# A change to a kernel

A Trainium2 kernel in raw Bass. Each change is traced through the code before it is run; then its result is given, and at the end why.

## The inputs

From the reference program:

~~~python
D_MODEL = 2048
BATCH = 1
SEQ = 256
DEPTH = 2
MLSTM_HEADS = 4
MLSTM_V_DIM = D_MODEL // (2 * MLSTM_HEADS)
MLSTM_QK_DIM = MLSTM_V_DIM // 2
MLSTM_CHUNK = 64
CONV_WIDTH = 4
HEAD_DIM = 64
ATTN_HEADS = D_MODEL // (2 * HEAD_DIM)
KV_HEADS = 4
WINDOW = 128
ATTN_BLOCK = WINDOW
D_FF = 4 * D_MODEL
NORM_EPS = 1e-6
N_MOD = 6
MLSTM_QK_W = MLSTM_HEADS * MLSTM_QK_DIM
MLSTM_V_W = MLSTM_HEADS * MLSTM_V_DIM
ATTN_Q_W = ATTN_HEADS * HEAD_DIM
ATTN_KV_W = KV_HEADS * HEAD_DIM
D_MIX = MLSTM_V_W + ATTN_Q_W
IN_SIZES = (MLSTM_QK_W, MLSTM_QK_W, MLSTM_V_W, MLSTM_V_W, MLSTM_HEADS, MLSTM_HEADS, ATTN_Q_W, ATTN_KV_W, ATTN_KV_W)
D_IN = sum(IN_SIZES)
N_A_LAYERS = DEPTH // 2
N_B_LAYERS = DEPTH - N_A_LAYERS
S5_WIDTH = D_MODEL
S5_GROUP = 16
S5_GROUPS = S5_WIDTH // S5_GROUP
S5_STATE = 64
DT_MIN = 1e-3
DT_MAX = 1e-1
FOX_HEAD_DIM = 128
FOX_HEADS = D_MODEL // FOX_HEAD_DIM
FOX_WIDTH = FOX_HEADS * FOX_HEAD_DIM
Q_BLOCK = 128
RMS_EPS = 1e-6
NEG_INF = -1e30
def setup_inputs(seed=0):
    out = dict(first_inputs(seed))
    for name, value in second_inputs(seed + 1).items():
        if name != "x":
            out[name + "_2"] = value
    return out
def setup_inputs(seed=0):
    import zlib
    import numpy as np
    out = dict(_drawn_inputs(seed))
    spreads = {}
    factors = {'conv_b': 8.0,
     'b_i': 8.0,
     'g_mlstm_head': 3.274,
     'norm_post_2': 3.005,
     's5_a_re_2': 8.0,
     's5_b_glu_2': 8.0,
     'kv_norm_2': 4.75}
    for name, (base, spread) in spreads.items():
        noise = np.random.default_rng([zlib.crc32(name.encode()), seed]).standard_normal(out[name].shape)
        drawn = base * np.exp(spread * noise) if base else spread * noise
        out[name] = jnp.asarray(drawn.astype(out[name].dtype))
    for name, factor in factors.items():
        out[name] = (out[name] * factor).astype(out[name].dtype)
    return out
~~~

## The kernel

This version passes the check below. Parts that the changes do not touch are left out, as marked.

~~~python
import numpy as np
from contextlib import ExitStack
import concourse.bass as bass
from concourse import mybir
F32 = mybir.dt.float32
F32R = mybir.dt.float32r
ALU = mybir.AluOpType
ACT = mybir.ActivationFunctionType
AX = mybir.AxisListType
P = 128
T = 256
KT = 16
D = 2048
BIG = -1e30
RING = 5
EPS = 1e-6
PRE_MIX, POST_MIX, PRE_MLP, POST_MLP, B_ADA, CONV_W, CONV_B, G_HEAD, G_ATT, SINK, GATE_B = (
    0, 16, 32, 48, 64, 160, 192, 200, 208, 216, 232)
PER_LAYER = 234
S5_PRE, S5_POST, S5_D, S5_BGLU, KV_G, FOX_PRE, FOX_POST, C_COL, KV_BF = (
    2 * PER_LAYER + n for n in (0, 16, 32, 48, 64, 80, 96, 112, 128))
N_PRM = 2 * PER_LAYER + 129
IDENT, NDIST, MASKT, MASKF, N_CST = 0, 128, 512, 640, 1024
SHIFT_A, SCALE_A, GATE_A, SHIFT_M, SCALE_M, GATE_M = range(6)
SLABS = [("ka", 0), ("gate", 0), ("va", 0),
         ("qa", 0), ("q", 0), ("k", 0), ("qa", 1), ("v", 0), ("v", 1), ("qa", 2), ("q", 1), ("k", 1),
         ("qa", 3), ("ka", 1), ("va", 1), ("qa", 4), ("v", 2), ("v", 3), ("qa", 5), ("q", 2), ("k", 2),
         ("qa", 6), ("v", 4), ("v", 5), ("qa", 7), ("v", 6), ("q", 3), ("k", 3), ("v", 7)]
SLABS += [("os", v) for v in range(8)]
AT_SLAB = {s: n for n, s in enumerate(SLABS)}
V_ORDER = {s: c for c, s in enumerate(s for s in SLABS if s[0] in ("va", "v"))}
AT_S = [AT_SLAB["k", h] + 3 for h in range(4)]
AT_V = [max(AT_S[h], AT_SLAB["v", 2 * h + 1]) + 3 for h in range(4)]
AT_HIGH = [max(AT_SLAB["os", 2 * h + 1] + 2, AT_V[3] + 1) for h in range(4)]
AT_G = AT_SLAB["gate", 0]
N_IN, N_LAYER = 37, 37 + 16 + 128
J_IN = [0, N_LAYER]
J_OUT = [37, N_LAYER + 37]
J_MLP = [53, N_LAYER + 53]
J_U = 2 * N_LAYER
J_Z, J_GLU, J_Y2, J_KV = J_U + 16, J_U + 32, J_U + 48, J_U + 64
J_FOX = J_KV + 33
J_Y3 = J_FOX + 32
N_SLABS = J_Y3 + 16
def up_slab(l, j, n):
    return J_MLP[l] + 32 * j + n
def down_slab(l, j, n):
    return J_MLP[l] + 32 * j + 16 + n
# ... lines 49 to 54 stand in the diff
          31, 32, 33, 33, 35, 36] + list(range(37, 51)) + spread(J_MLP[0] + 3, J_MLP[0] + 110, 82)
         + [J_IN[1] + n for n in (3, 4, 10, 15, 16, 18, 19, 24, 25, 29, 30, 31, 32, 33)]
         + [J_MLP[1] + n for n in (4, 6, 8)] + spread(J_MLP[1] + 19, J_MLP[1] + 31, 13))
TILES_AFTER = {}
for _i, _j in enumerate(AFTER):
    TILES_AFTER.setdefault(_j, []).append(32 + _i)
TURNS = [J_OUT[0], down_slab(0, 3, 0), J_OUT[1], down_slab(1, 3, 0), J_Y2, J_Y3]
SIDE = 3
IN_DIRECT = [18, 21, 24, 27, 30]
DIRECT = (list(range(RAMP)) + IN_DIRECT + [s + 16 + r for s in TURNS[:-1] for r in range(SIDE)]
          + [J_FOX, J_FOX + 1])
SPLIT = {j: j + 1 for j in range(RAMP + 1, N_SLABS - 1) if j + 1 not in DIRECT and (j not in DIRECT or j in IN_DIRECT)}
SPLIT[J_FOX - 1], SPLIT[J_FOX] = J_FOX + 2, J_FOX + 3
del SPLIT[J_FOX + 2]
GROUPS = [slice(0, 1), slice(1, 2), slice(2, 4), slice(4, 8), slice(8, 12), slice(12, 16)]
POS, TILE_POS, OUT_POS, LOADS = {}, {}, [], []
def _slab_next(j):
    POS[j] = len(LOADS)
    LOADS.append(("slab", j))
def _tile_next(t):
    TILE_POS[t] = len(LOADS)
    LOADS.append(("tile", t))
for _k in range(16):
    _tile_next(_k)
    _tile_next(16 + _k)
for _j in range(RAMP, N_SLABS):
    _slab_next(_j)
    for _t in TILES_AFTER.get(_j, []):
        _tile_next(_t)
    if _j == J_GLU + 1:
        for _c in range(8):
            OUT_POS.append(len(LOADS))
            LOADS.append(("out", _c))
FREE_AT, _n = [], 0
for _kind, _j in LOADS:
    _n += _kind == "tile" or _kind == "slab" and _j not in DIRECT
    FREE_AT.append(_n)
BANK_OF = [j if j < RAMP else j % 3 for j in range(N_SLABS)]
HI_AT, _n = [], 0
for _j in range(N_SLABS):
    _n += _j not in DIRECT
    HI_AT.append(_n)
PLACE_OF = [-1 if j in DIRECT else HI_AT[j] % 2 for j in range(N_SLABS)]
def before(j, of):
    return max([i for i in range(max(0, j - 8), j) if of[i] == of[j]], default=-1)
class Tally:
    def __init__(self, sem):
        self.sem, self.n = sem, 0
    def up(self):
        self.n += 1
        return 1
def build(nc, d, out):
    ctx = ExitStack()
    with ctx:
        base = (nc.sbuf_base + 63) // 64 * 64
        top = nc.sbuf_usable_end
        kb = 1024
        def at(name, shape, off, dt=F32):
            return nc.alloc_sbuf_tensor_at(name, (P, *shape), dt, offset=off)
        def psum(name):
            return ctx.enter_context(nc.psum_tensor(name, [P, 512], F32))
# ... lines 116 to 123 left out
        PRM = at("prm", (N_PRM,), o); o += (4 * N_PRM + 63) // 64 * 64
        MOD = at("mod", (12, 16), o); o += 768
# ... lines 126 to 148 left out
        TACC = at("tacc", (3, T), A0)
        TS = [at(f"ts{i}", (3, T), A0 + 3 * kb * (i + 1)) for i in range(3)]
# ... lines 151 to 188 left out
        YT = [m(f"yt{i}", (T,), 90 + i) for i in range(2)]
# ... lines 190 to 215 left out
        NB = m("nb", (16,), 82)
# ... lines 217 to 237 left out
        s_free = sem("s_free")
# ... lines 239 to 241 left out
        s_cst, s_prm, s_x, s_out = sem("s_cst"), sem("s_prm"), sem("s_x"), sem("s_out")
# ... lines 243 to 247 left out
        s_xs, s_xsum, s_rx = sem("s_xs"), sem("s_xsum"), sem("s_rx")
# ... lines 249 to 272 left out
        s_pa5, s_pd5 = sem("s_pa5"), sem("s_pd5")
        s_att, s_atr, s_atk = sem("s_att"), sem("s_atr"), sem("s_atk")
        s_cz, s_cb, s_cp, s_cc = sem("s_cz"), sem("s_cb"), sem("s_cp"), sem("s_cc")
        s_bt, s_k0m, s_k0, s_kst = sem("s_bt"), sem("s_k0m"), sem("s_k0"), sem("s_kst")
        s_abl, s_aq, s_ab, s_abk = sem("s_abl"), sem("s_aq"), sem("s_ab"), sem("s_abk")
        s_pb = [sem(f"s_pb{i}") for i in range(3)]
        s_ks = sem("s_ks")
        s_xq, s_hx, s_h0 = sem("s_xq"), sem("s_hx"), sem("s_h0")
        s_x8, s_step = sem("s_x8"), sem("s_step")
        s_zt, s_yq, s_yu, s_gel = (sem(f"s_{n}") for n in ("zt", "yq", "yu", "gel"))
        s_zz, s_gt2, s_os, s_yt = sem("s_zz"), sem("s_gt2"), sem("s_os"), sem("s_yt")
        s_gg, s_gh, s_gl, s_nb = sem("s_gg"), sem("s_gh"), sem("s_gl"), sem("s_nb")
        s_fd, s_fa, s_kt, s_kd = sem("s_fd"), sem("s_fa"), sem("s_kt"), sem("s_kd")
        s_fs, s_fm, s_fx, s_fp, s_ft, s_fc, s_fv, s_fo = (
            sem(f"s_{n}") for n in ("fs", "fm", "fx", "fp", "ft", "fc", "fv", "fo"))
        s_fz, s_fg, s_fh, s_fl = (sem(f"s_{n}") for n in ("fz", "fg", "fh", "fl"))
        def bc(ap, n):
            return ap.rearrange("p (a t) -> p a t", a=1).to_broadcast([ap.shape[0], n, ap.shape[1]])
        def over_c(ap):
            return ap.rearrange("p (g c) -> p g c", c=1).to_broadcast([ap.shape[0], ap.shape[1], 16])
        def by_step(ap):
            return ap.rearrange("p (j s) -> p s j", j=4)
        def in_fours(ap):
            return ap.rearrange("p (s j) -> p s j", j=4)
        def tensor(e):
            release = {}
            def claim(b):
                if b in release:
                    e.wait_ge(release[b][0], release[b][1])
                return BK[b]
            def mm(o_, l_, r_, start, stop):
                return e.matmul(o_, l_, r_, start=start, stop=stop, skip_group_check=True)
            def tr(o_, i_):
                n = i_.shape[0]
                return e.transpose(o_, i_, ident[0:n, 0:n])
            def slab(j, x, first=None, order=range(KT)):
                e.wait_ge(s_hi, HI_AT[j])
                e.wait_ge(s_ev, max(1, before(j, BANK_OF) + 1))
                bank, w = BK[BANK_OF[j]], PLACE_OF[j]
                for q, k in enumerate(order):
                    if first:
                        first(k)
                    mm(bank[:, :], WH[w][:, k, :], x(k).rearrange("p a t -> p (a t)"), q == 0, False)
                e.wait_ge(s_free, FREE_AT[POS[j]])
                for q, k in enumerate(order):
                    last = mm(bank[:, 0:T], WL[w][:, k, :], x(k)[:, 0, :], False, q == KT - 1)
                last.then_inc(s_slab, 1)
            def hx(k):
                return HX[:, k, :, :]
            def h_chunk(i):
                def first(k):
                    if k % 4 == 0:
                        e.wait_ge(s_hh, 4 * (i + 1) + k // 4 + 1)
                        e.wait_ge(s_hl, 4 * (i + 1) + k // 4 + 1)
                return first
            def c_everywhere():
                e.wait_ge(s_one, 1)
                e.wait_ge(s_c, 16)
                for b in range(4):
                    mm(BK[4 + b][:, :], ONES[0:1, 0:128], CROW[0:1, 512 * b:512 * b + 512], True, True).then_inc(s_crow, 1)
# ... lines 333 to 343 stand in the diff
                last.then_inc(s_slab, RAMP)
                for r in range(3, RAMP):
                    release[r] = (s_ev, r + 1)
            def side(i):
                j0 = TURNS[i] + 16
                e.wait_ge(s_ev, j0)
                places = [POS[j0 + r] for r in range(SIDE)]
                for p_ in places:
                    e.wait_ge(s_raw[p_ % RING], 16 * (p_ // RING + 1))
                for q in GROUPS:
                    for r in range(SIDE):
                        for k in range(q.start, q.stop):
                            if r == 0:
                                e.wait_ge(s_xh, 16 * i + k + 1)
                            c0 = 0 if k < 8 else T
                            last = mm(BK[BANK_OF[j0 + r]][:, c0:c0 + T], RAW[places[r] % RING][:, k, :], SQ[:, k, :],
                                      k % 8 == 0, k % 8 == 7)
                        if q.stop == KT:
                            last.then_inc(s_slab, 1)
            def unsplit(j, h):
                e.wait_ge(s_ev, before(j, BANK_OF) + 1)
                e.wait_ge(s_raw[POS[j] % RING], 16 * (POS[j] // RING + 1))
                for k in range(KT):
                    c0 = 0 if k < 8 else T
                    last = mm(BK[BANK_OF[j]][:, c0:c0 + T], RAW[POS[j] % RING][:, k, :], h[:, k, :], k % 8 == 0,
                              k % 8 == 7)
                last.then_inc(s_slab, 1)
            def x_sum():
                bank = claim(3)
                for k in range(KT):
                    e.wait_ge(s_xs, k + 1)
                    last = mm(bank[:, 0:T], ONES[:, 0:128], HF[:, k, :], k == 0, k == KT - 1)
                last.then_inc(s_xsum, 1)
                release[3] = (s_rx, 1)
            def y_sums(i):
                ones = ONES[:, 0:128]
                yy = claim(3)[:, 0:T]
                e.wait_ge(s_yadd, 14 * (i + 1))
                mm(yy, ones, TACC[:, 0, :], True, False)
                if i < 5:
                    xy = claim(4)
                    mm(xy[:, :], ones, TACC[:, 1:3, :].rearrange("p a t -> p (a t)"), True, False)
                e.wait_ge(s_ysq, 16 * i + 16)
                mm(yy, ones, TS[15 % 3][:, 0, :], False, True).then_inc(s_ysum, 1)
                release[3] = (s_ry, i + 1)
                if i < 5:
                    e.wait_ge(s_y2, 16 * i + 16)
                    e.wait_ge(s_t1, 16 * i + 16)
                    mm(xy[:, :], ones, TS[15 % 3][:, 1:3, :].rearrange("p a t -> p (a t)"), False, True).then_inc(s_xsum, 1)
                    release[4] = (s_sx, i + 1)
            def v_turned(l, i, src):
                kind, n = SLABS[i]
                bank = claim(5)
                e.wait_ge(s_ev, J_IN[l] + i + 1)
                tr(bank[:, 0:128], src[:, 0:128])
                tr(bank[:, 128:256], src[:, 128:256]).then_inc(s_vt, 1)
                c = 10 * l + V_ORDER[kind, n]
                release[5] = (s_vd, c + 1)
            def gates(l):
                bank = claim(5)
# ... lines 404 to 407 left out
            def scores(l, i):
# ... lines 409 to 411 left out
                halves = [(claim(3 + par), slice(64 * par, 64 * par + 64)) for par in range(2)]
# ... lines 413 to 426 left out
            def values(l, i):
# ... lines 428 to 432 left out
                for blk in range(2):
                    for par in range(2):
                        v = slice((2 * pair + par) * 64, (2 * pair + par) * 64 + 64)
                        a = slice(64 * par, 64 * par + 64)
# ... lines 437 to 461 left out
            def m_values(l, h):
# ... lines 463 to 466 left out
                for i in range(2):
                    v = slice(256 * h + 128 * i, 256 * h + 128 * i + 128)
# ... lines 469 to 507 left out
            def first_out(l, mixed):
# ... lines 509 to 512 left out
                for part in (list(range(8, 16)) + list(range(4)), range(4, 8)):
# ... lines 514 to 516 left out
                    e.wait_ge(s_free, FREE_AT[POS[j]])
# ... lines 518 to 566 left out
            def s5_tables(m):
# ... lines 568 to 575 left out
                for n in range(3):
                    for g in range(4):
                        if m == 40 + 16 * n + 3 * g:
# ... lines 579 to 582 left out
                            for i in range(4):
                                for ri in range(2):
                                    for w in range(4):
                                        rows = slice(32 * w, 32 * w + 32)
# ... lines 587 to 590 left out
            def s5_inputs(q):
# ... lines 592 to 597 left out
                for ri in range(2):
                    for i in range(4):
                        for w in range(4):
                            rows = slice(32 * w, 32 * w + 32)
# ... lines 602 to 606 left out
            def s5_outputs(q):
# ... lines 608 to 612 left out
                for n in range(3):
                    for w in range(4):
                        rows = slice(32 * w, 32 * w + 32)
# ... lines 616 to 618 left out
                for j in range(4):
                    for ri in range(2):
                        for w in range(4):
                            rows = slice(32 * w, 32 * w + 32)
# ... lines 623 to 628 left out
            def third():
# ... lines 630 to 634 left out
                for n in range(16):
                    slab(J_Z + n, hx)
# ... lines 637 to 643 left out
                for n in range(16):
                    slab(J_GLU + n, hx, None if n else passed)
# ... lines 646 to 676 left out
            def f_values(h):
                bank, tf, v = claim(7), PF[h % 3], slice(128 * h, 128 * h + 128)
# ... lines 679 to 716 left out
        def scalar(e):
# ... lines 718 to 730 left out
            def half(j, dst, rows=slice(0, P), scale=1.0):
# ... lines 732 to 739 left out
            def x_rms_first():
# ... lines 741 to 745 left out
                rsqrt(RS[:, :], BK[3][:, 0:T], D, LN0[:, :], s_rx)
            def to_h_first(c, shift):
                q = slice(4 * c, 4 * c + 4)
# ... lines 749 to 759 left out
            def y_parts(i, n, gg):
                y, ts = YT[n % 2][:, :], TS[n % 3] if n else TACC
# ... lines 762 to 767 left out
                act(ts[:, 0, :], y, ACT.Square).then_inc(s_ysq, 1)
                if i < 5:
                    act(ts[:, 2, :], y, ACT.Square, scale=gg[:, n:n + 1]).then_inc(s_y2, 1)
# ... lines 771 to 779 left out
            def to_h(i, scale, shift=None):
                e.wait_ge(s_ry, i + 1)
                e.wait_ge(s_sx, i + 1)
                rsqrt(RS[:, :], SX[:, :], D, LN[i][:, :], s_rx)
                def chunk(c):
                    q = slice(4 * c, 4 * c + 4)
# ... lines 786 to 800 left out
            def mixer_half(l, n):
                kind, i = SLABS[n]
                j = J_IN[l] + n
                if kind == "gate":
                    half(j, GT[0:36, :], slice(0, 36))
# ... lines 806 to 843 left out
            def att_exp(l, i):
# ... lines 845 to 848 left out
                for par in range(2):
# ... lines 850 to 852 left out
                    for blk, s in ((0, slice(0, 256)), (1, slice(256, 384))):
                        n = 2 * par + blk
                        act(t_[:, s], t_[:, s], ACT.Exp, scale=0.125, bias=nm[:, n:n + 1], accum_out=rs[:, n:n + 1])
                    last = act(es[:, 2 * par:2 * par + 2], nm[:, 2 * par:2 * par + 2], ACT.Exp,
                               bias=PRM[:, at_:at_ + 1])
                last.then_inc(s_ex, 1)
            def att_probs(l, i):
# ... lines 860 to 863 left out
                for par in range(2):
                    t_ = TA[i % 2][par]
                    for n, q in ((0, slice(0, 256)), (1, slice(256, 384))):
# ... lines 867 to 887 left out
            def att_high(l):
                for g in range(2):
                    e.wait_ge(s_qn, 2 * l + g + 1)
                    for k in range(4 * g, 4 * g + 4):
                        c = PER_LAYER * l + G_ATT + k
                        last = act(QA[:, k, :], QA[:, k, :], ACT.Copy, scale=PRM[:, c:c + 1])
                    last.then_inc(s_ag, 1)
                    e.wait_ge(s_ag, 2 * l + g + 1)
                    q = slice(4 * g, 4 * g + 4)
# ... lines 897 to 927 left out
            def m_high(l, h):
                q = slice(2 * h, 2 * h + 2)
# ... lines 930 to 992 left out
            def s5_parameters(m):
# ... lines 994 to 1009 left out
                for n in range(4):
# ... lines 1011 to 1017 left out
                    if m in (b, b + 1):
                        rows, c = slice(64 * (m - b), 64 * (m - b) + 64), slice(16 * (m - b), 16 * (m - b) + 16)
# ... lines 1020 to 1125 left out
            def z_tanh(n):
                if n:
                    e.wait_ge(s_zz, n)
                e.wait_ge(s_ev, J_Z + n + 1)
                act(ZT[:, :], Z[:, n, :], ACT.Tanh, scale=0.5).then_inc(s_zt, 1)
            def glu_half(n):
                if n >= 2:
                    e.wait_ge(s_gl, 17 + n - 2)
                half(J_GLU + n, ZF[n % 2][:, :])
            def glu_tanh(n):
                e.wait_ge(s_nb, 1)
                e.wait_ge(s_ev, J_GLU + n + 1)
                act(ZF[n % 2][:, :], ZF[n % 2][:, :], ACT.Tanh, scale=0.5, bias=NB[:, n:n + 1]).then_inc(s_gt2, 1)
# ... lines 1139 to 1141 left out
            def third():
                to_h(3, PRM[:, S5_PRE:S5_PRE + 16])
# ... lines 1144 to 1150 left out
                for n in range(17):
# ... lines 1152 to 1155 left out
                    if n:
                        half(J_Z + n - 1, Z[:, n - 1, :])
                    next_high(J_Z + n)
# ... lines 1159 to 1171 left out
                for n in range(16):
                    if n:
                        glu_half(n - 1)
                    if n:
                        next_high(J_GLU + n)
# ... lines 1177 to 1180 left out
                for n in range(16):
# ... lines 1182 to 1189 left out
                    if n:
                        y_parts(4, n - 1, PRM[:, S5_POST:S5_POST + 16])
                y_half(4, 15, 0.25)
                y_parts(4, 15, PRM[:, S5_POST:S5_POST + 16])
                y_rms(4)
            def kv_half(n):
                if n == 0:
                    half(J_KV, CN[0:16, :], slice(0, 16))
# ... lines 1198 to 1213 left out
            def f_exp(h):
# ... lines 1215 to 1219 left out
                for c, q in ((0, slice(0, 256)), (1, slice(256, 384))):
# ... lines 1221 to 1233 left out
            def fourth():
                to_h(4, PRM[:, KV_G:KV_G + 16])
# ... lines 1236 to 1243 left out
                for c in range(4):
                    q = slice(4 * c, 4 * c + 4)
# ... lines 1246 to 1256 left out
                for n in range(16):
# ... lines 1258 to 1265 left out
                    if n:
                        y_parts(5, n - 1, PRM[:, FOX_POST:FOX_POST + 16])
                y_half(5, 15, 0.5)
                y_parts(5, 15, PRM[:, FOX_POST:FOX_POST + 16])
# ... lines 1270 to 1277 left out
            e.wait_ge(s_prm, 16)
# ... lines 1279 to 1288 left out
        def vector(e):
            own, own4 = Tally(s_v), Tally(s_x8)
            def settled(ins):
                ins.then_inc(s_v, own.up())
                e.wait_ge(s_v, own.n)
            def tt(o_, a_, b_, op):
                return e.tensor_tensor(o_, a_, b_, op)
            def ts(o_, a_, s1, s2, op0, op1=None):
                if op1 is None:
                    return e.tensor_scalar(o_, a_, s1, None, op0)
                return e.tensor_scalar(o_, a_, s1, s2, op0, op1)
# ... lines 1300 to 1308 left out
            def low(j):
# ... lines 1310 to 1313 left out
                tt(WL[w][:, :, :], RAW[POS[j] % RING][:, :, :], WH[w][:, :, :].bitcast(F32),
                   ALU.subtract).then_inc(s_free, 1)
            def next_low(j):
                for t in TILES_AFTER.get(j, []):
                    tile(t)
                if j in SPLIT:
                    low(SPLIT[j])
            def tile(t):
                p, k = divmod(t, 16)
                l, piece = PIECES[p]
                place = TILE_POS[t]
                raw = RAW[place % RING][:, :, :].rearrange("p a b -> p (a b)")
                e.wait_ge(s_raw[place % RING], 16 * (place // RING + 1))
                stt(raw, raw, 0.5, CB[:, :], ALU.mult, ALU.mult, MOD[:, 6 * l + piece, k:k + 1]).then_inc(s_free, 1)
                if p > 1 and k == 15:
                    e.wait_ge(s_free, FREE_AT[place])
                    ended(p, slice(0, 16)).then_inc(s_mod, 1)
            def ended(p, q):
                l, piece = PIECES[p]
                col_ = MOD[:, 6 * l + piece, q]
                b0 = PER_LAYER * l + B_ADA + 16 * piece
                last = tt(col_, col_, PRM[:, b0 + q.start:b0 + q.stop], ALU.add)
                if piece in (SCALE_A, SCALE_M):
                    settled(last)
                    g = PER_LAYER * l + (PRE_MIX if piece == SCALE_A else PRE_MLP)
                    last = stt(col_, col_, 1.0, PRM[:, g + q.start:g + q.stop], ALU.add, ALU.mult)
                if piece in (GATE_A, GATE_M):
                    settled(last)
                    g = PER_LAYER * l + (POST_MIX if piece == GATE_A else POST_MLP)
                    last = tt(col_, col_, PRM[:, g + q.start:g + q.stop], ALU.mult)
                return last
# ... lines 1345 to 1347 left out
            def scaled(k, gs, first=False):
                stt((HF if first else SQ)[:, k, :], X[:, k, :], gs[:, k:k + 1], RS[:, :], ALU.mult,
                    ALU.mult).then_inc(s_hs, 1)
            def h_chunk_low(i, c):
                q = slice(4 * c, 4 * c + 4)
# ... lines 1353 to 1366 left out
            def gate(i):
                if i < 4:
                    return modulation(i // 2, GATE_M if i % 2 else GATE_A)
                return PRM[:, S5_POST:S5_POST + 16]
            def y_add(i, n):
                q = slice(0, 1 if i == 5 else 3)
# ... lines 1373 to 1380 left out
            def y_slab(i, n):
# ... lines 1382 to 1385 left out
                next_low(TURNS[i] + n)
                if n == 15:
                    y_add(i, 14)
            def x_new(i):
# ... lines 1390 to 1392 left out
                if i < 5:
# ... lines 1394 to 1399 left out
                    ts(SX[:, :], SX[:, :], 0.0, None, ALU.max).then_inc(s_sx, 1)
# ... lines 1401 to 1409 left out
                def normed(g, q):
                    e.wait_ge(s_rx, i + 2)
# ... lines 1412 to 1421 left out
            def gate_taken(l):
# ... lines 1423 to 1430 left out
                ts(gi, gi, PRM[0:4, b0:b0 + 1], None, ALU.add)
                ts(gf, gf, PRM[0:4, b0 + 1:b0 + 2], None, ALU.add).then_inc(s_gd, 1)
            def gates_scanned(l):
# ... lines 1434 to 1440 left out
                ts(GR[0:4, 0, :], gf, -1.0, None, ALU.mult)
# ... lines 1442 to 1454 left out
            def conv(l, i, s):
# ... lines 1456 to 1461 left out
                settled(ts(co, cv[:, 0:T], PRM[:, w0:w0 + 1], PRM[:, b0:b0 + 1], ALU.mult, ALU.add))
                for t in range(1, 3):
                    settled(stt(co, cv[:, t:t + T], PRM[:, w0 + t:w0 + t + 1], co, ALU.mult, ALU.add))
                stt(co, cv[:, 3:3 + T], PRM[:, w0 + 3:w0 + 4], co, ALU.mult, ALU.add).then_inc(s_cv, 1)
# ... lines 1466 to 1469 left out
            def att_max(l, i):
# ... lines 1471 to 1484 left out
                for par in range(2):
                    for n, q in ((0, slice(0, 256)), (1, slice(256, 384))):
                        last = e.tensor_reduce(mx[:, 2 * par + n:2 * par + n + 1], TA[i % 2][par][:, q], AX.X, ALU.max)
                settled(last)
                for par in range(2):
                    at_ = 16 * l + (2 * pair + par) * 4 + i % 4
                    last = ts(nm[:, 2 * par:2 * par + 2], mx[:, 2 * par:2 * par + 2], -0.125,
# ... lines 1492 to 1506 left out
            def att_normed(l):
                e.wait_ge(s_ar, l + 1)
                for g in range(2):
                    q = slice(4 * g, 4 * g + 4)
                    tt(QA[:, q, :], QA[:, q, :], bc(ARS[:, :], 4), ALU.mult).then_inc(s_qn, 1)
            def att_low(l):
                for g in range(2):
                    q = slice(4 * g, 4 * g + 4)
# ... lines 1515 to 1540 left out
            def m_normed(l, h):
                e.wait_ge(s_hr, 4 * l + h + 1)
                e.wait_ge(s_hn, 4 * l + h + 1)
                for n in range(2):
                    c = PER_LAYER * l + G_HEAD + 2 * h + n
                    last = stt(MF[:, 2 * h + n, :], HN[:, n, :], PRM[:, c:c + 1], DN[:, :], ALU.mult, ALU.mult)
# ... lines 1547 to 1556 left out
            def m_low(l, h):
                q = slice(2 * h, 2 * h + 2)
# ... lines 1559 to 1613 left out
            def s5_parameters(n):
# ... lines 1615 to 1620 left out
                if n == 9:
# ... lines 1622 to 1624 left out
                    for dst, add in ((sn, 0.0), (cs, float(np.pi / 2))):
                        settled(ts(t8, th, add, 1.0 / two_pi, ALU.add, ALU.mult))
                        settled(ts(t8, t8, magic, None, ALU.add))
                        settled(ts(t8, t8, -magic, None, ALU.add))
# ... lines 1629 to 1631 left out
                        settled(ts(dst, dst, add, top_, ALU.add, ALU.min))
                        last = ts(dst, dst, -top_, None, ALU.max)
                    last.then_inc(s_pd5, 1)
                if n == 11:
# ... lines 1636 to 1639 left out
                    ts(arr, cs, -1.0, None, ALU.add)
# ... lines 1641 to 1661 left out
                if n == 14:
# ... lines 1663 to 1666 left out
                    settled(ts(a2i, t10, 2.0, None, ALU.mult))
# ... lines 1668 to 1673 left out
                if n == 15:
# ... lines 1675 to 1679 left out
                    ts(TAB4[:, 1, 0, :], t10, 2.0, None, ALU.mult)
                    ts(TAB4[:, 1, 1, :], t10, -2.0, None, ALU.mult).then_inc(s_pd5, 1)
                if n == 18:
# ... lines 1683 to 1689 left out
                    ts(TAB8[:, 1, 0, :], t10, 2.0, None, ALU.mult)
                    ts(TAB8[:, 1, 1, :], t10, -2.0, None, ALU.mult).then_inc(s_pd5, 1)
# ... lines 1692 to 1697 left out
                for k in range(3):
                    b = 40 + 16 * k
                    if b <= n < b + 4:
                        g = slice(32 * ((n - b) // 2), 32 * ((n - b) // 2) + 32)
# ... lines 1702 to 1725 left out
            def layer(l):
                for n in range(0 if l else RAMP, N_IN):
# ... lines 1728 to 1741 left out
                    next_low(J_IN[l] + n)
# ... lines 1743 to 1753 left out
                for j in range(4):
                    for n in range(16):
# ... lines 1756 to 1761 left out
                        next_low(up_slab(l, j, n))
                        if l == 1:
                            s5_parameters(32 * j + n)
                    for n in range(16):
# ... lines 1766 to 1773 left out
                        else:
                            next_low(down_slab(l, j, n))
# ... lines 1776 to 1786 left out
            def times_a4(c, first, n):
                g = slice(8 * c, 8 * c + 8)
# ... lines 1789 to 1794 left out
                    e.wait_ge(s_x8, done)
                settled(tt(S4[:, :, :, 0:n], P4[:, 0, :, :, 0:n], P4[:, 1, ::-1, :, 0:n], ALU.add))
            def combined(c):
                e.wait_ge(s_hx, 8 * c + 8)
                times_a4(c, 1, 32)
                g = slice(8 * c, 8 * c + 8)
                tt(H[:, :, g, 2:65:2], H[:, :, g, 2:65:2], S4[:, :, :, :], ALU.add).then_inc(s_x8, own4.up())
            def scan(s):
                if s == 1:
                    e.wait_ge(s_x8, 8)
                    e.wait_ge(s_pd5, 5)
                else:
                    e.wait_ge(s_step, 3 * (s - 1))
                src = H[:, :, :, 2 * s].rearrange("p (a r) g -> p a r g", a=1).to_broadcast([P, 2, 2, 64])
                tt(PR[:, :, :, :], TAB8, src, ALU.mult).then_inc(s_step, 1)
                e.wait_ge(s_step, 3 * s - 2)
                tt(SS[:, :, :], PR[:, 0, :, :], PR[:, 1, ::-1, :], ALU.add).then_inc(s_step, 1)
                e.wait_ge(s_step, 3 * s - 1)
                dst = H[:, :, :, 2 * s + 2]
                tt(dst, dst, SS[:, :, :], ALU.add).then_inc(s_step, 1)
            def filled(c):
                if c == 0:
                    e.wait_ge(s_step, 3 * 31)
                times_a4(c, 2, 31)
                g = slice(8 * c, 8 * c + 8)
                tt(H[:, :, g, 3:64:2], H[:, :, g, 3:64:2], S4[:, :, :, 0:31], ALU.add).then_inc(s_x8, own4.up())
            def s5_out(q):
                e.wait_ge(s_yq, q + 1)
                stt(U[:, q, :], U[:, q, :], PRM[:, S5_D + q:S5_D + q + 1], BK[3 + q % 5][:, 0:256],
                    ALU.mult, ALU.add).then_inc(s_yu, 1)
            def split(q):
                e.wait_ge(s_gh, q + 1)
                tt(in_fours(HX[:, q, 1, :]), by_step(U[:, q, :]), in_fours(HX[:, q, 0, :].bitcast(F32)),
                   ALU.subtract).then_inc(s_gl, 1)
            def z_gated(n):
                e.wait_ge(s_zt, n + 1)
                stt(Z[:, n, :], ZT[:, :], 1.0, Z[:, n, :], ALU.add, ALU.mult).then_inc(s_zz, 1)
            def glu_gated(n):
                zf = ZF[n % 2][:, :]
                e.wait_ge(s_gt2, n + 1)
                settled(stt(in_fours(zf), in_fours(zf), 1.0, by_step(U[:, n, :]), ALU.add, ALU.mult))
                tt(zf, zf, Z[:, n, :], ALU.mult).then_inc(s_gg, 1)
            def glu_low(n):
                e.wait_ge(s_gh, 17 + n)
                tt(GO[:, n, 1, :], ZF[n % 2][:, :], GO[:, n, 0, :].bitcast(F32), ALU.subtract).then_inc(s_gl, 1)
            def third():
                for n in range(16):
                    if n:
                        u_joined(n - 1)
                    if n == 1:
                        e.wait_ge(s_slab, J_U + SIDE)
                        e.wait_ge(s_cb, 4)
                        e.memset(H[:, :, :, 0], 0.0).then_inc(s_h0, 1)
                    next_low(J_U + n)
                    if n == 5:
                        combined(0)
                    if n >= 6 and n % 2 == 0:
                        combined(n // 2 - 2)
                steps = 0
                for n in range(17):
                    if n:
# ... lines 1856 to 1880 stand in the diff
                    if n >= 2:
                        glu_gated(n - 2)
                    if n:
                        next_low(J_GLU + n)
                    if n >= 2:
                        glu_low(n - 2)
                for n in range(16):
                    if n == 0:
                        joined(J_GLU + 15, ZF[1][:, :])
                        glu_gated(14)
                        glu_low(14)
                        glu_gated(15)
                        glu_low(15)
                    else:
                        joined(J_Y2 + n - 1, YT[(n - 1) % 2][:, :], 0.25)
                    y_slab(4, n)
                joined(J_Y2 + 15, YT[1][:, :], 0.25)
                x_new(4)
            def f_taken():
                e.wait_ge(s_half, J_KV + 1)
                tt(CG[0:16, :], BK[BANK_OF[J_KV]][0:16, 0:T], CN[0:16, :], ALU.add).then_inc(s_ev, 1)
                e.wait_ge(s_ev, J_KV + 1)
                ts(CG[0:16, :], CG[0:16, :], PRM[0:16, KV_BF:KV_BF + 1], None, ALU.add).then_inc(s_fd, 1)
            def f_scanned():
                cg, cn = CG[0:16, :], CN[0:16, :]
                e.wait_ge(s_fa, 1)
                settled(stt(cg, cg, 0.0, cn, ALU.min, ALU.subtract))
                settled(e.tensor_tensor_scan(cn, ONES[0:16, :], cg, 0.0, ALU.mult, ALU.add))
                settled(ts(cn, cn, -(128.0 ** 0.5), None, ALU.mult))
                settled(e.memset(CNR[0:48, :].bitcast(F32), 0.0))
                settled(e.tensor_copy(CNR[0:16, :], cn))
                tt(CNR[32:48, :], cn, CNR[0:16, :].bitcast(F32), ALU.subtract).then_inc(s_fd, 1)
            def v_turned(v):
                e.wait_ge(s_kt, v + 1)
                e.tensor_copy(VF[:, :, 128 * v:128 * v + 128],
                              BK[3 + v % 2][:, 0:256].rearrange("p (a f) -> p a f", a=2)).then_inc(s_kd, 1)
            def f_max(h):
                s = h % 2
                x4, tf = XF[:, 4 * s:4 * s + 4], TF[s]
                if h >= 2:
                    e.wait_ge(s_fx, h - 1)
                e.wait_ge(s_fs, h + 1)
                settled(tt(tf[:, :], BK[3 + s][:, 0:384], CST[:, MASKF:MASKF + 384], ALU.add))
                e.tensor_reduce(x4[:, 0:1], tf[:, 0:256], AX.X, ALU.max)
                settled(e.tensor_reduce(x4[:, 1:2], tf[:, 256:384], AX.X, ALU.max))
                ts(x4[:, 0:2], x4[:, 0:2], -(128.0 ** -0.5), None, ALU.mult).then_inc(s_fm, 1)
            def f_probs(h):
                s = h % 2
                x4, pf = XF[:, 4 * s:4 * s + 4], PF[h % 3]
                e.wait_ge(s_fx, h + 1)
                settled(e.reciprocal(x4[:, 2:4], x4[:, 2:4]))
                ts(pf[:, 0:256], pf[:, 0:256], x4[:, 2:3], None, ALU.mult)
                ts(pf[:, 256:384], pf[:, 256:384], x4[:, 3:4], None, ALU.mult).then_inc(s_fp, 1)
            def f_copied(h):
                e.wait_ge(s_ft, h + 1)
                e.tensor_copy(PF[h % 3][:, :], BK[5 + h % 2][:, 0:384]).then_inc(s_fc, 1)
            def f_out(h):
                e.wait_ge(s_fv, h + 1)
                e.tensor_copy(QF[:, h, :], BK[7][:, 0:256]).then_inc(s_fo, 1)
            def f_gated(n):
# ... lines 1941 to 1948 left out
            def fourth():
                for n in range(33):
                    if n == 1:
                        f_taken()
                    elif 2 <= n <= 17:
                        joined(J_KV + n - 1, KF[:, n - 2, :])
                    elif n:
                        joined(J_KV + n - 1, FV[n % 2][:, :])
                    next_low(J_KV + n)
                    if n == 3:
                        f_scanned()
                    if 1 <= n <= 16:
                        scaled(n - 1, PRM[:, FOX_PRE:FOX_PRE + 16])
                    if n >= 19:
                        v_turned(n - 19)
                joined(J_KV + 32, FV[1][:, :])
                for c in range(4):
                    h_chunk_low(5, c)
                for n in range(32):
                    if n:
                        joined(J_FOX + n - 1, QF[:, n - 1, :] if n <= 16 else ZZ[:, n - 17, :])
                    next_low(J_FOX + n)
                    if n < 2:
                        v_turned(14 + n)
                    if n >= 18:
                        f_low(n - 18)
                    if n >= 17:
                        f_gated(n - 17)
                    for h in range(16):
                        if n == h + 6:
                            f_out(h)
                        if n == h + 5:
                            f_copied(h)
                        if n == h + 3:
                            f_probs(h)
                        if n == h + 2:
                            f_max(h)
                for n in range(16):
                    if n == 0:
                        joined(J_FOX + 31, ZZ[:, 15, :])
                        f_low(14)
                        f_gated(15)
                        f_low(15)
                    else:
                        joined(J_Y3 + n - 1, YT[(n - 1) % 2][:, :], 0.5)
                    y_slab(5, n)
                joined(J_Y3 + 15, YT[1][:, :], 0.5)
                x_new(5)
            e.memset(ONES[:, :], 1.0).then_inc(s_one, 1)
            e.memset(TINY, 1e-30).then_inc(s_one, 1)
            e.memset(EPSC, EPS).then_inc(s_one, 1)
            e.memset(GRR[0:36, :, :].bitcast(F32), 0.0).then_inc(s_one, 1)
            for b in range(4):
                e.wait_ge(s_ct0, b + 1)
                q = slice(512 * b, 512 * b + 512)
                stt(CB[:, q], CTANH[:, q], 1.0, BK[4 + b][:, :], ALU.add, ALU.mult).then_inc(s_cb0, 1)
            e.wait_ge(s_cb0, 4)
            gs, sh = MOD[:, SCALE_A, :], MOD[:, SHIFT_A, :]
            for k in range(KT):
                tile(k)
# ... lines 2009 to 2024 stand in the diff
                s0 = PER_LAYER * l + SINK
                settled(ts(MINUS_SINKS[:, 16 * l:16 * l + 16], PRM[:, s0:s0 + 16], -1.0, None, ALU.mult))
            h_chunk_low(-1, 3)
            low(RAMP)
            low(RAMP + 1)
            layer(0)
            layer(1)
            third()
            fourth()
        def source(j):
            for l in range(2):
                if j < J_OUT[l]:
                    return d["w_in"][l, j - J_IN[l]]
                if j < J_MLP[l]:
                    return d["w_out"][l, j - J_OUT[l]]
                if j < J_MLP[l] + 128:
                    part, n = divmod(j - J_MLP[l], 32)
                    return d["w_up"][l, 16 * part + n] if n < 16 else d["w_down"][l, 16 * part + n - 16]
            for first, name in ((J_Y3, "fox_w_out"), (J_FOX, "fox_w_in"), (J_KV, "kv_w"), (J_Y2, "s5_w_out"),
                                (J_GLU, "s5_w_glu"), (J_U, "s5_w_in")):
                if j >= first:
                    return d[name][j - first]
        def sync(e):
            def load(place, src):
                if place >= RING:
                    kind, n = LOADS[place - RING]
                    if kind == "out":
                        e.wait_ge(s_yq, 2 * n + 2)
                    elif kind == "slab" and n in DIRECT:
                        e.wait_ge(s_slab, n + 1)
                    else:
                        e.wait_ge(s_free, FREE_AT[place - RING])
                dst = RAW[place % RING][:, :, :].rearrange("p a b -> p (a b)")
                e.dma_start(dst, src).then_inc(s_raw[place % RING], 16)
            def load_b(q):
                if q >= 3:
                    e.wait_ge(s_xq, 4 * (q - 2))
                e.dma_start(PB[q % 3][:, 0, :, :], d["s5_b"][q]).then_inc(s_pb[q % 3], 16)
                e.dma_start(PB[q % 3][:, 1:4, :, :], ab_keep[q]).then_inc(s_pb[q % 3], 16)
            def others(j):
                if j == J_MLP[1] + 6:
                    e.wait_ge(s_slab, J_MLP[1] + SIDE)
                    e.dma_start(AP_[:, 0:3, :], d["s5_ap"]).then_inc(s_tab, 16)
                    e.dma_start(CR[:, :, :, :], d["s5_c"]).then_inc(s_tab, 16)
                if j == J_U + 6:
                    e.wait_ge(s_slab, J_U)
                    e.wait_ge(s_abk, 256)
                    for q in range(3):
                        load_b(q)
                if j == J_U + 10:
                    e.wait_ge(s_kst, 48)
                    e.dma_start(KS[:, :, :, :], k_keep).then_inc(s_ks, 16)
                for q in range(3, 16):
                    if j == J_U + q + 5:
                        load_b(q)
            e.dma_start(CROW[0:1, :], d["c_row"]).then_inc(s_c, 16)
            for place, (kind, n) in enumerate(LOADS):
                if place in (10, 20):
                    for r in range(3 * (place // 20), 3 * (place // 20) + 3):
                        e.dma_start(RAMPW[r][:, :, :].rearrange("p a b -> p (a b)"), source(r)).then_inc(s_rampw[r], 16)
# ... lines 2085 to 2094 left out
                if place == 4:
                    e.dma_start(PRM[:, :], d["prm"]).then_inc(s_prm, 16)
# ... lines 2097 to 2145 left out
def layout(i):
# ... lines 2147 to 2189 left out
    for off, v in ((S5_PRE, i["norm_pre_2"][0]), (S5_POST, i["norm_post_2"][0]), (S5_D, i["s5_d_2"][0]),
                   (S5_BGLU, i["s5_b_glu_2"][0]), (KV_G, i["kv_norm_2"]), (FOX_PRE, i["norm_pre_2"][1]),
# ... lines 2192 to 2229 left out
~~~

## The check

Each version is built for the chip and then run in the instruction-level simulator with its race detector on. The run must end, and the outputs must be finite and agree with the reference within bounds. A version can fail by a data race, a semaphore race, a deadlock, NaN or inf, wrong values, a read of memory that it has not written, or a refusal by the build. The simulator fills memory that was never written with NaN and refuses most reads of bytes that still belong to an earlier tile.

## Change 1, to the kernel above

~~~diff
--- before.py
+++ after.py
@@ -49,6 +49,7 @@
 PIECES = [(0, SCALE_A), (0, SHIFT_A), (0, GATE_A), (0, SCALE_M), (0, SHIFT_M), (0, GATE_M),
           (1, SCALE_A), (1, SHIFT_A), (1, GATE_A), (1, SCALE_M), (1, SHIFT_M), (1, GATE_M)]
 RAMP = 6
+RAMP_STEPS = [slice(0, 4), slice(4, 8), slice(8, 12), slice(12, 14), slice(14, 16)]
 def spread(first, last, n):
     return [first + (last - first) * i // (n - 1) for i in range(n)]
 AFTER = ([8, 9, 10, 11, 12, 13, 14, 15, 16, 16, 17, 18, 19, 19, 20, 21, 22, 22, 23, 24, 25, 25, 26, 27, 28, 29, 30, 31,
@@ -333,11 +334,11 @@
                     release[4 + b] = (s_cb0, b + 1)
             def ramp():
                 banks = [claim(BANK_OF[r]) for r in range(RAMP)]
-                for c in range(4):
+                for q in RAMP_STEPS:
                     for r in range(RAMP):
-                        if c == 0:
+                        if q.start == 0:
                             e.wait_ge(s_rampw[r], 16)
-                        for k in range(4 * c, 4 * c + 4):
+                        for k in range(q.start, q.stop):
                             e.wait_ge(s_hf, k + 1)
                             c0 = 0 if k < 8 else T
                             last = mm(banks[r][:, c0:c0 + T], RAMPW[r][:, k, :], HF[:, k, :], k % 8 == 0, k % 8 == 7)
@@ -1856,25 +1857,29 @@
                         joined(J_Z + n - 1, Z[:, n - 1, :])
                     else:
                         u_joined(15)
-                    next_low(J_Z + n)
+                    if n < 16:
+                        next_low(J_Z + n)
                     if n in (0, 2):
                         combined(6 + n // 2)
                     if n >= 3:
                         for _ in range(min(3 if n < 8 else 2, 31 - steps)):
                             steps += 1
                             scan(steps)
-                    if n:
+                    if 0 < n < 16:
                         z_gated(n - 1)
-                ts(NB[:, :], PRM[:, S5_BGLU:S5_BGLU + 16], 0.5, None, ALU.mult).then_inc(s_nb, 1)
                 for c in range(10):
                     if c < 8:
                         filled(c)
+                    if c == 0:
+                        z_gated(15)
+                        ts(NB[:, :], PRM[:, S5_BGLU:S5_BGLU + 16], 0.5, None, ALU.mult).then_inc(s_nb, 1)
                     if 1 <= c < 9:
                         s5_out(2 * c - 2)
                         s5_out(2 * c - 1)
                     if c >= 2:
                         split(2 * c - 4)
                         split(2 * c - 3)
+                next_low(J_GLU)
                 for n in range(16):
                     if n:
                         joined(J_GLU + n - 1, ZF[(n - 1) % 2][:, :])
@@ -2009,16 +2014,16 @@
                 tile(16 + k)
                 if k % 4 == 0 and k:
                     h_chunk_low(-1, k // 4 - 1)
-                if k % 4 == 3:
-                    q = slice(k - 3, k + 1)
-                    e.wait_ge(s_prm, 16)
-                    e.wait_ge(s_free, FREE_AT[TILE_POS[16 + k]])
-                    ended(0, q)
-                    settled(ended(1, q))
-                    if k == 3:
-                        e.wait_ge(s_rx, 1)
-                    for i in range(k - 3, k + 1):
-                        scaled(i, gs, True)
+                for q in RAMP_STEPS:
+                    if k == q.stop - 1:
+                        e.wait_ge(s_prm, 16)
+                        e.wait_ge(s_free, FREE_AT[TILE_POS[16 + k]])
+                        ended(0, q)
+                        settled(ended(1, q))
+                        if k == 3:
+                            e.wait_ge(s_rx, 1)
+                        for i in range(q.start, q.stop):
+                            scaled(i, gs, True)
             e.wait_ge(s_cst, 16)
             tt(PK[:, :], ident[:, 0:16], ident[:, 32:48], ALU.add).then_inc(s_pk, 1)
             for l in range(2):
~~~

### Trace

1. Hunks in the diff's order.
 - `RAMP_STEPS` is new: slices 0-4, 4-8, 8-12, 12-14, 14-16.
 - Tensor `ramp()` walks these instead of four chunks of 4. It touches `RAMPW[r]`, `HF`, the ramp banks, `s_rampw` and `s_hf`.
 - Vector `third()`, 17-trip loop: `next_low(J_Z + n)` now runs only for n < 16, and `z_gated(n - 1)` only for 0 < n < 16.
 - Vector `third()`, 10-trip loop: `z_gated(15)` and the `NB` write move in, after `filled(0)`. `next_low(J_GLU)` moves to after that loop. `WL`, `RAW`, `s_free`, `Z`, `s_zz`, `NB` and `s_nb` are touched.
 - Vector prologue: `ended` and `scaled` run per `RAMP_STEPS` slice. `MOD`, `HF`, `s_v` and `s_hs` are touched.

2. Ramp on the tensor queue. The first trip has q = 0-4: each r waits `s_rampw[r]` at 16, then k = 0..3 wait `s_hf` 1..4. Step 12-14 has k = 12, 13, and step 14-16 has k = 14, 15. Every (r, k) pair occurs once, and k rises within each bank. Could the finer steps disturb accumulation? The start flag falls on k = 0 (columns 0:T) and k = 8 (columns T:2T) of one bank. The Trainium skill's PSUM page says a starting matmul clears the written bits of the whole 2 KiB bank, not the data. At k = 8 the first half of that bank has already had its k = 7, so nothing later accumulates there. `q.start == 0` is true exactly once. The final `last` is still r = 5, k = 15, which carries `then_inc(s_slab, RAMP)`. Closed.

3. Vector prologue. At k = 3, 7, 11 the behaviour is the old one. At k = 13, q = 12-14: tiles 0..13 and 16..29 are issued, and `FREE_AT[TILE_POS[29]]` is 28, because the tiles alternate k, 16+k in `LOADS`. `s_free` reaches 28 with the vector engine's own `tile(29)`, already issued. `ended(0, q)` and `ended(1, q)` change `MOD` columns 12-13 only. Then `scaled(12)` and `scaled(13)` run.
 At k = 15, q = 14-16 waits for 32 and does 14 and 15. Is any column ended twice or missed? The slices partition 0..16, so neither happens. The extra `settled` calls go through `own.up()`, so the values waited on follow. The `s_rx` wait stays at k == 3, before the first `HF` write. `s_hs` still rises to 16 in the order 0..15. `h_chunk_low(-1, 3)` still follows the loop.
 The body of `to_h_first` is left out. The increments it can wait for still come in the same order and to the same total, and no vector wait on chunk 3 lies between k = 13 and k = 15. Closed.

4. `z_gated` and `NB`. In the 17-trip loop n = 1..15 gives `z_gated(0)` to `z_gated(14)`. `z_gated(15)` comes at c == 0, so all 16 run in order and `s_zz` ends at 16. `z_gated(15)` waits `s_zt` at 16. Scalar's `z_tanh(15)` needs `s_zz` 15, given by `z_gated(14)` at n = 15, and `s_ev` J_Z + 16, given by `joined(J_Z + 15)` at n = 16. Both precede it. `Z[:, 15, :]` was written by that join.
 `NB` is read by `glu_tanh` after `s_nb` 1, still incremented once. Does `filled(0)` ahead of them need anything from them? It waits `s_step` at 93 and `s_x8`. The scan steps number 3×5 for n = 3..7, then 2 each for n = 8..15, which gives 31 at n = 15. These are vector increments issued earlier. Closed.

5. The moved `next_low(J_GLU)`. Previously n = 16 called `next_low(J_Z + 16)`, and J_Z + 16 = J_GLU, so the same call ran before the c loop. What does it do? `J_U` = 2×181 = 362, so `J_GLU` = 394. No tiles remain after layer 1's early MLP slabs. `SPLIT[394]` = 395, since neither 394 nor 395 is in `DIRECT`: the nearest direct slabs are J_U..J_U+2 = 362..364 and J_KV = 426 upward. So the call is `low(395)`, which reads `RAW[POS[395] % RING]` and increments `s_free`. Does anybody need that increment during the c loop?

6. The load list around it. After slab 395 the list inserts eight out loads: `if _j == J_GLU + 1: for _c in range(8): ... LOADS.append(("out", _c))`. Let p0 = `POS[395]`. Slab 394 is at p0 - 1, 393 at p0 - 2, 392 at p0 - 3 and 391 at p0 - 4. Out c is at p0 + 1 + c. With `RING` = 5 the sync queue's `load(place, src)` waits on `LOADS[place - 5]`:
 - out 0 waits for slab 391, out 1 for 392, out 2 for 393, out 3 for 394;
 - out 4 (place p0 + 5) waits for slab 395, in the same ring slot as p0;
 - out 5 waits `s_yq` at 2, and so on.
 For a slab not in `DIRECT` the wait is `e.wait_ge(s_free, FREE_AT[place - RING])`. The last `low` before the c loop is now `next_low(J_Z + 15)` at n = 15, that is `low(394)`. It frees what out 3 needs, but not what out 4 needs.

7. Could `s_free` reach `FREE_AT[p0]` another way? `FREE_AT` counts each tile and each non-direct slab once, and out loads not at all. Therefore `FREE_AT[p0]` = `FREE_AT[p0 - 1]` + 1, and that last one is slab 395's. The printed increments of `s_free` are the one in `low` and the one in `tile`, one per load, in list order. In the c loop `filled`, `z_gated`, `s5_out` and `split` increment `s_x8`, `s_zz`, `s_yu` and `s_gl`, never `s_free`. So out 4 cannot be loaded until `low(395)` runs, after the c loop.

8. Does the c loop need out 4? Sync lets an out slot go with `e.wait_ge(s_yq, 2 * n + 2)`, so out n serves q = 2n and 2n + 1, and out 4 serves q = 8 and 9. `s5_out(q)` has `e.wait_ge(s_yq, q + 1)`. Trips by hand:
 - c = 1 takes q = 0, 1 (out 0); c = 2 takes 2, 3; c = 3 takes 4, 5; c = 4 takes 6, 7 (out 3). All these can load.
 - c = 5 does `filled(5)`, then `s5_out(8)`, which waits `s_yq` ≥ 9.
 The tensor side, `s5_outputs(8)`, has its waiting lines left out. Its operand is the out table in the ring, and those bytes arrive only by that load; in the passing code a wait for the load is the only safe reading.

9. Following the cycle: vector at c = 5 waits for `s_yq` 9. Tensor at `s5_outputs(8)` waits for out 4's `s_raw`. Sync, in order, waits at place p0 + 5 for `s_free` = `FREE_AT[p0]`. That increment is `low(395)`, in `next_low(J_GLU)`, behind vector's own wait. The vector queue is strict FIFO by the Trainium skill's TensorE page, so `low(395)` cannot overtake. In the old order `low(395)` ran at n = 16, before the loop, and the cycle was absent.

10. Can `low(395)` be unnecessary at that moment because of ring slack? Five slots hold 395 and out 0..3, which is exactly full. Eight out tables are needed to finish the loop, so slack covers only the first four. The suspicion stands.

11. Weighing: the ramp split, the prologue split and the `z_gated`/`NB` move are consistent. Delaying `low(395)` keeps a ring slot that out 4 must reuse, while the loop ahead of it consumes out 4. This does not depend on timing, and no wrong data is read first, because all parties are stopped in waits. The forecast is a hang in the S5 output loop at `s5_out(8)`. One inferred link is the unseen wait in `s5_outputs`.

Verdict before the run: it deadlocks (chance of passing: 4 in 100).

### Result

The version deadlocked.

~~~text
DeadlockException: Deadlock detected!
simulate(): machine quiescent with 23 timeline(s) still parked — deadlock:
  core 0 I-11795: parked on SemWait { wait: SyncWait { sync_type: semaphore, id: 227, ant_name: Some("s_yq"), wait_mode: sem_ge_imm, wait_value: Some(9), wait_reg: None }, receive_overhead_ns: 7 }
  core 0 I-1430: parked on SemWait { wait: SyncWait { sync_type: semaphore, id: 105, ant_name: Some("s_free"), wait_mode: sem_ge_imm, wait_value: Some(565), wait_reg: None }, receive_overhead_ns: 0 }
  core 0 I-29130: parked on SemWait { wait: SyncWait { sync_type: semaphore, id: 101, ant_name: Some("s_raw1"), wait_mode: sem_ge_imm, wait_value: Some(1888), wait_reg: None }, receive_overhead_ns: 12 }
  core 0 I-33861: parked on SemWait { wait: SyncWait { sync_type: semaphore, id: 96, ant_name: Some("barrier_Pool_Activation_PE_DVE_SP_gather"), wait_mode: sem_ge_imm, wait_value: Some(4), wait_reg: None }, receive_overhead_ns: 8 }
  core 0 I-5918: parked on SemWait { wait: SyncWait { sync_type: semaphore, id: 228, ant_name: Some("s_yu"), wait_mode: sem_ge_imm, wait_value: Some(9), wait_reg: None }, receive_overhead_ns: 8 }
[cut]
~~~

## Trying a fix

Step 9 found this cycle: `s_yq` at 9 is the wait of `s5_out(8)`, `s_free` at 565 is the wait for out 4, and `s_raw1` at 1888 is its arrival. The repair must issue `low(395)` before trip 5; trip 0, after `filled(0)` and `NB`, keeps most of the delay.

~~~diff
--- before.py
+++ after.py
@@ -1874,4 +1874,5 @@
                         z_gated(15)
                         ts(NB[:, :], PRM[:, S5_BGLU:S5_BGLU + 16], 0.5, None, ALU.mult).then_inc(s_nb, 1)
+                        next_low(J_GLU)
                     if 1 <= c < 9:
                         s5_out(2 * c - 2)
@@ -1880,5 +1881,4 @@
                         split(2 * c - 4)
                         split(2 * c - 3)
-                next_low(J_GLU)
                 for n in range(16):
                     if n:
~~~

Slab 395 is released before any `s5_out`, so the load of out 4 can go while outs 0 to 3 are consumed. The number and order of `s_free` increments stay the same. The left-out waits of `low` were met before this loop in the passing version, so they likely need nothing from it. The remaining risk is a race from the other moves that the hang hid, such as `z_gated(15)` after `filled(0)`; the trace gives no sign of one. Chance of passing: 93 in 100.

The patched version passed the check.

The passing run bears out the cycle and the place of `next_low(J_GLU)`; the patched version was not run on a chip. The patch cures the fault. "keeps most of the delay" is false: the call now follows `filled(0)`, `z_gated(15)` and `NB`, not ten trips. "before trip 5" is too strict: a call in trip 5 ahead of `s5_out(8)` would also break this cycle (not run). The waits in `low` stand in left-out lines; that they need nothing from the c loop rests on the old order, which ran the same call before it and passed.

## Why change 1 failed

A load that reuses a ring slot must not wait for a release that stands, in one in-order queue, behind a wait that needs that load. Here vector's wait in `s5_out(8)` needs it through the tensor engine, which consumes out 4. That VectorE's queue is strict FIFO comes from the Trainium skill's TensorE page; the ring arithmetic comes from the code. Before the change, the call at n = 16 protected these lines. A chip would also hang, since these semaphores can never reach the awaited values (not run).

The trace in hindsight. The forecast was right, by the right cause. Step 6 decided it by placing out 4 in slab 395's ring slot; steps 8 and 9 turned that into the hang. They rested on a left-out wait inside `s5_outputs`; the parked `s_raw1` wait at 1888, which is the arrival count of place 586, settles that doubt. Step 3 left the body of `to_h_first` open, and the patched version passes with those hunks in place, though no run tested them alone.

To carry over. When a call that frees a ring slot is moved past a loop, list which later load reuses the slot and whether any wait in that loop needs the load, directly or through another engine.
